# A change to a kernel

A Trainium2 kernel in Tile. Each change is traced through the code before it is run; then its result is given, and at the end why.

## The inputs

From the reference program:

~~~python
D_MODEL = 2048
BATCH = 1
SEQ = 256
DEPTH = 1
MLA_HEADS = 8
MLA_NOPE = 128
MLA_ROPE = 64
MLA_QK = MLA_NOPE + MLA_ROPE
MLA_V = 128
Q_LORA = 512
KV_LORA = 256
ROPE_THETA = 10000.0
Q_BLOCK = 128
ML_HEADS = 8
ML_DQK = 128
ML_DV = 128
ML_CONV = 4
ML_CHUNK = 64
F_BIAS_LO = 3.0
F_BIAS_HI = 6.0
MLA_W = MLA_HEADS * MLA_V
ML_W = ML_HEADS * ML_DV
N_GROUPS = 4
EXP_PER_GROUP = 8
N_EXPERTS = N_GROUPS * EXP_PER_GROUP
TOP_K = 2
D_FF_EXPERT = 512
EPS = 1e-6
IN_SIZES = (Q_LORA, KV_LORA, MLA_ROPE, 2 * ML_HEADS * ML_DQK, ML_HEADS * ML_DV, ML_W, ML_HEADS, ML_HEADS, D_MODEL, D_MODEL)
IN_COLS = Q_LORA + KV_LORA + MLA_ROPE + 2 * ML_HEADS * ML_DQK + ML_HEADS * ML_DV + ML_W + 2 * ML_HEADS + 2 * D_MODEL
kernel_name = "hybrid_mla_mlstm_hmoe_adaln"
~~~

The reference program's inputs, by name, type and shape:

~~~text
x: float32 [1, 256, 2048]
c: float32 [1, 2048]
positions: int32 [1, 256]
w_ada: float32 [1, 2048, 12288]
b_ada: float32 [1, 12288]
norm_mix_g: float32 [1, 2048]
w_in: float32 [1, 2048, 9040]
q_a_norm_g: float32 [1, 512]
w_uq: float32 [1, 512, 1536]
kv_a_norm_g: float32 [1, 256]
w_ukv: float32 [1, 256, 2048]
q_norm_g: float32 [1, 192]
k_norm_g: float32 [1, 192]
conv_w: float32 [1, 4, 2048]
conv_b: float32 [1, 2048]
b_mlstm_gates: float32 [1, 2, 8]
mlstm_norm_g: float32 [1, 1024]
w_proj_a: float32 [1, 1024, 2048]
w_proj_b: float32 [1, 1024, 2048]
w_out: float32 [1, 2048, 2048]
norm_ffn_g: float32 [1, 2048]
w_group: float32 [1, 2048, 4]
b_group: float32 [1, 4]
w_router: float32 [1, 2048, 32]
b_router: float32 [1, 32]
w_gate_e: float32 [1, 32, 2048, 512]
w_up_e: float32 [1, 32, 2048, 512]
w_down_e: float32 [1, 32, 512, 2048]
~~~

## The kernel

This version passes the check below. Parts that the changes do not touch are left out, as marked.

~~~python
from contextlib import ExitStack
import numpy as np
import concourse.bass as bass
import concourse.tile as tile
from concourse import mybir
from concourse._compat import with_exitstack
F32 = mybir.dt.float32
F32R = mybir.dt.float32r
I32 = mybir.dt.int32
U32 = mybir.dt.uint32
AF = mybir.ActivationFunctionType
ALU = mybir.AluOpType
AX = mybir.AxisListType
PSUM = bass.MemoryType.PSUM
P = 128
T = 256
D = 2048
KT = D // P
H = 8
EPS = 1e-6
# ... lines 21 to 41 stand in the diff
ADA_SKIP = 12
HEAD_N = 7 + HEAD_QK
WHOLE = 8
def _slots(*spec):
    out, n = {}, 0
    for name, w in spec:
        out[name] = slice(n, n + w)
        n += w
    return out, n
COLS, NCOLS = _slots(("b_ada", 96), ("mix_g", 16), ("qa_g", 4), ("kva_g", 2), ("qn_g", 1), ("qr_g", 1), ("kn_g", 1),
                     ("kr_g", 1), ("conv_w", 64), ("conv_b", 16), ("ml_g", 8), ("ffn_g", 16), ("gate_b", 16),
                     ("route_b", 36), ("inv", 1), ("cond", 16))
CONST, NCONST = _slots(("ident", 128), ("ustrict", 128), ("iota1", 128), ("giota", 32), ("eiota", 32),
                       ("ltmask", 32), ("static", 32), ("ecol", 1), ("scol", 1))
MASKS, NMASKS = _slots(("causal", 128), ("mask_st", 384), ("upper", 256), ("rot", 128), ("dup", 128), ("sel8", 64), ("sel2", 8))
DENSE = 0
HEAVY = [("dense", 0)]
LIGHT = [("stack", r, 4) for r in (3, 7, 11)] + [("stack", 1, 2)] + [("stack", r, 4) for r in (15, 19, 23)]
LAST = ("stack", 27, 4)
@with_exitstack
# ... lines 62 to 68 stand in the diff
    big = ctx.enter_context(tc.tile_pool(name="big", bufs=9))
    w4 = ctx.enter_context(tc.tile_pool(name="w4", bufs=W4))
    gx = ctx.enter_context(tc.tile_pool(name="gx", bufs=8))
    def bank(name):
# ... lines 73 to 78 stand in the diff
        return x.rearrange("p a t -> p (a t)")
    def by2(x):
        return x.rearrange("p (a t) -> p a t", t=T)
    xs = keep.tile([P, KT, T], F32, name="xs")
    cols = keep.tile([P, NCOLS], F32, name="cols")
    const = keep.tile([P, NCONST], F32, name="const")
    mod = keep.tile([P, 96], F32, name="mod")
    gs = keep.tile([P, 2, KT], F32, name="gs")
# ... lines 87 to 96 left out
    def con(name, a=0, b=None, p1=P):
        s = CONST[name]
        return const[:p1, s.start + a:(s.stop if b is None else s.start + b)]
    ident = con("ident")
    crow = u8("crow")
    nc.sync.dma_start(crow[0:1], c)
    for i in range(2):
        nc.sync.dma_start(xs[:, 8 * i:8 * i + 8], xT[:, 8 * i:8 * i + 8])
# ... lines 105 to 107 left out
    cond = u8("cond")
    for i in range(4):
        s = slice(i * 512, (i + 1) * 512)
        b = bank("cb")
        pe.matmul(b, ones[0:1], crow[0:1, s], start=True, stop=True)
        act.activation(cond[:, s], b, AF.Silu)
    pool.memset(lg, NEG)
    vec.tensor_scalar(bada1, col("b_ada", 0, 96), 1.0, None, op0=ALU.add)
    def ada(i):
        raw = u8("raw")
        nc.sync.dma_start(raw, w_ada[i])
        vec.scalar_tensor_tensor(raw, raw, 1.0, cond, op0=ALU.mult, op1=ALU.mult, accum_out=mod[:, i:i + 1])
    def ada_bias(a, b):
        vec.tensor_tensor(mod[:, a:b], mod[:, a:b], col("b_ada", a, b - a), op=ALU.add)
    def ada_gain(which, k0, k1, base, g):
        s = slice(base + k0, base + k1)
        if k1 - k0 == 1:
            vec.tensor_scalar(gs[:, which, k0:k1], mod[:, s], bada1[:, s], col(g, k0), op0=ALU.add, op1=ALU.mult)
        else:
            vec.tensor_tensor(gs[:, which, k0:k1], mod[:, s], bada1[:, s], op=ALU.add)
            vec.tensor_tensor(gs[:, which, k0:k1], gs[:, which, k0:k1], col(g, k0, k1 - k0), op=ALU.mult)
# ... lines 129 to 134 stand in the diff
    masks = a1.tile([P, NMASKS], F32, name="masks")
    def msk(name, a=0, b=None, p1=P):
        s = MASKS[name]
        return masks[:p1, s.start + a:(s.stop if b is None else s.start + b)]
# ... lines 139 to 145 stand in the diff
        return by2(t2(name, dt))
    def split(raw):
        n = raw.shape[-1]
        both = w8("whl", F32R)
        hi, lo = both[:, :n], both[:, 1024:1024 + n]
        keep = tc.keep_in_program_order if pinned else lambda x: x
        keep(act.activation(hi, raw, AF.Copy))
        keep(vec.tensor_tensor(lo, raw, hi.bitcast(F32), op=ALU.subtract))
        return hi, lo
    pinned = []
    def split_act(src, name, make=None):
        hi, lo = [make(name + x, "tx" + x, F32R) if make else pair(name + x, F32R) for x in "hl"]
        act.activation(hi, src, AF.Copy)
        vec.tensor_tensor(lo, src, hi.bitcast(F32), op=ALU.subtract)
        return hi, lo
    def mm3(out, wh, wl, xh, xl, first, last):
        pe.matmul(out, wh, xh, start=first, stop=False)
        pe.matmul(out, wh, xl, start=False, stop=False)
        pe.matmul(out, wl, xh, start=False, stop=last)
    ssum = bank("ssum")
    for i in range(8):
        sq = pair("sq")
        act.activation(sq, xs[:, 2 * i:2 * i + 2], AF.Square)
        for j in range(2):
            pe.matmul(ssum[:, :T], ones, sq[:, j], start=i + j == 0, stop=i + j == 8)
    rstd = t2("rstd")
    rsqrt(rstd[:, :T], ssum[:, :T], D)
    hh = [u8("hh", F32R).rearrange("p (k t) -> p k t", t=T) for _ in range(2)]
    hl = [u8("hl", F32R).rearrange("p (k t) -> p k t", t=T) for _ in range(2)]
# ... lines 175 to 179 left out
    ada_done = {47: lambda: ada_bias(32, 48), 79: lambda: ada_gain(1, 0, KT, 64, "ffn_g"),
                63: lambda: ada_bias(48, 64), 95: lambda: ada_bias(80, 96)}
    side, pend = [], []
    ticks, headless = [0], [False, 0]
    def step():
        while side:
            try:
                next(side[0])
                return
            except StopIteration:
                side.pop(0)
    def tick():
# ... lines 192 to 195 left out
        if headless[1] > ADA_SKIP and rest_ada and (ticks[0] * ADA_NUM) // ADA_DEN > ((ticks[0] - 1) * ADA_NUM) // ADA_DEN:
            i = rest_ada.pop(0)
            ada(i)
            ada_done.get(i, lambda: None)()
    def emit():
        w, fn, after = pend.pop(0)
# ... lines 202 to 205 left out
    def push(raw, fn, after=None):
        pend.append((split(raw), fn, after))
        if len(pend) > 1:
            emit()
    def flush():
        while pend:
            emit()
    def load(src):
        raw = u8("raw")
        nc.sync.dma_start(raw, src)
        return raw
    def push_block(raw, out, kt, xh, xl, after=None):
        for h in range(kt // 8):
            def fn(wh, wl, h=h):
                for k in range(8):
                    n = h * 8 + k
                    s = slice(k * P, (k + 1) * P)
                    mm3(out, wh[:, s], wl[:, s], xh(n), xl(n), n == 0, n == kt - 1)
            push(raw[:, h * 1024:(h + 1) * 1024], fn, after if h == kt // 8 - 1 else None)
    def evac(src, name, gain=None):
        t = t2(name)
        if gain:
            act.activation(t, src, AF.Identity, scale=col(gain))
        else:
            act.activation(t, src, AF.Copy)
        return by2(t)
    def square(src):
        t = t2("sq")
        act.activation(t, src, AF.Square)
        return by2(t)
    hb = [bank("hb") for _ in range((HEAD_N + 1) // 2)]
    hblk = [hb[i // 2][:, (i % 2) * T:(i % 2 + 1) * T] for i in range(HEAD_N)]
    part = {}
    def half_pair(src, half, after):
        raw = load(src[half])
        b = bank("hp")
        for i in range(2):
            push_block(raw[:, i * 1024:(i + 1) * 1024], b[:, i * T:(i + 1) * T], 8, lambda k: hhk(k + 8 * half),
                       lambda k: hlk(k + 8 * half), (lambda: after(b)) if i else None)
    def v_half(nh, half, after):
        vb = [bank("vb") for _ in range(2)]
        for g in range(2):
            raw = load(w_mlv[nh, 2 * half + g])
            for q in range(2):
                def fn(wh, wl, n0=g * 4 + q * 2):
                    for j in range(2):
                        n = n0 + j
                        k = n + 8 * half
                        ns = slice(j * 512, j * 512 + 512)
                        for tt in range(2):
                            ts = slice(tt * P, (tt + 1) * P)
                            pe.matmul(vb[tt], hhk(k)[:, ts], wh[:, ns], start=n == 0, stop=False)
                            pe.matmul(vb[tt], hlk(k)[:, ts], wh[:, ns], start=False, stop=False)
                            pe.matmul(vb[tt], hhk(k)[:, ts], wl[:, ns], start=False, stop=n == 7)
                push(raw[:, q * 1024:(q + 1) * 1024], fn, (lambda: after(vb)) if g == 1 and q == 1 else None)
            yield
# ... lines 262 to 268 stand in the diff
        def after(bs):
            for key, b in zip(keys, bs if isinstance(bs, list) else [bs]):
                vec.tensor_tensor(part[key], b, part[key], op=ALU.add)
            if then:
                then()
        return after
    def first_halves():
        for i in range(6):
            half_pair(w_half[i], 0, keep_part(("qk", i)))
            yield
        for nh in range(2):
            yield from v_half(nh, 0, keep_part(("v", nh, 0), ("v", nh, 1)))
# ... lines 281 to 283 left out
    trig = t2("trig")
    cs, sn = trig[:, :T], trig[:, T:]
    def rope_tables():
        pi = a2.tile([P, T], I32, name="pi", tag="t2")
        nc.sync.dma_start(pi, pos.to_broadcast([P, T]))
        pf = t2("pf")
# ... lines 290 to 292 left out
        kq, uq = t2("kq"), t2("uq")
# ... lines 294 to 302 left out
    cq, sqc, ckv, nar, qk = [], [], [], [], [None] * 8
    def conv(i, src):
        if qk[i // 2] is None:
            qk[i // 2] = pairx("qk", "txh")
        t = qk[i // 2]
        y = t[:, i % 2]
        act.activation(y, src, AF.Identity, bias=col("conv_b", i), scale=col("conv_w", 48 + i))
        for s in (1, 2, 3):
            vec.scalar_tensor_tensor(y[:, s:], src[:, :T - s], col("conv_w", 16 * (3 - s) + i), y[:, s:],
# ... lines 312 to 314 left out
    def head_out():
        cq.extend(evac(hb[i], "cq") for i in range(2))
        ckv.append(evac(hb[2], "ckv"))
        nar.append(t2("nar"))
        act.activation(nar[0][:, :T], hblk[6], AF.Copy)
        sqc.extend(square(hb[i]) for i in range(3))
        yield
        tc.keep_in_program_order(act.activation(trig, trig, AF.Sin))
# ... lines 323 to 345 left out
        for i, (src, g, rr) in enumerate(((cq[0], "qa_g", r[:, :T]), (cq[1], "qa_g", r[:, :T]), (ckv[0], "kva_g", r[:, T:]))):
# ... lines 347 to 352 left out
    vv, kro = [], []
# ... lines 354 to 381 left out
        if which not in stat:
# ... lines 383 to 396 left out
    def q_gemm():
        for ch in (2, 0, 1):
            raw = load(w_uq[ch])
            for half in range(2):
                b = bank("qb")
                def fn(wh, wl, b=b):
                    for j in range(2):
                        for k in range(4):
                            s = slice(j * 512 + k * P, j * 512 + (k + 1) * P)
                            xh, xl = cn[k // 2]
# ... lines 407 to 417 left out
    def k_rope():
        kb = bank("kb")
        pe.matmul(kb[:, :T], msk("dup", p1=64), nar[0][0:64, :T], start=True, stop=True)
        kd = t2("kd")
        vec.tensor_scalar(kd[:, :T], kb[:, :T], col("kr_g"), None, op0=ALU.mult)
        act.activation(kd[:, T:], kb[:, :T], AF.Square)
        kro.append(None)
        kro.append(kd[:, T:])
# ... lines 426 to 429 left out
    def qk_scale():
        rqf = rq.rearrange("p a h -> p (a h)")
        act.activation(rqf, stat["q"][:, 0:16], AF.Sqrt, bias=epsc, scale=1.0 / 192)
        row = a2.tile([8, T], F32, name="rrow", tag="t2")
        act.activation(row, stat["k"][:8, :T], AF.Sqrt, bias=epsc[:8], scale=1.0 / 192)
        vec.reciprocal(rqf, rqf)
        vec.tensor_scalar(rqf, rqf, SC, None, op0=ALU.mult)
        vec.reciprocal(row, row)
        yield
        act.activation(sel2, msk("sel2", p1=40), AF.Copy)
# ... lines 440 to 452 left out
    def kv_gemm():
        xh, xl = cn[2]
        raw = load(w_ukv[0])
        for half in range(2):
            bs = [bank("kb") for _ in range(2)]
            def fn(wh, wl, bs=bs):
                for i in range(4):
                    for k in range(2):
                        s = slice(i * 256 + k * P, i * 256 + (k + 1) * P)
                        mm3(bs[i // 2][:, (i % 2) * T:(i % 2 + 1) * T], wh[:, s], wl[:, s], xh[:, k], xl[:, k], k == 0, k == 1)
            def after(bs=bs, half=half):
                for i in range(2):
                    s = square(bs[i])
                    kn[2 * half + i] = evac(bs[i], "kn", "kn_g")
                    side.append(head_stat("k", 2 * half + i, s, kro[1]))
            push(raw[:, half * 1024:(half + 1) * 1024], fn, after)
        raw = load(w_ukv[1])
        for nh in range(2):
            vb = [bank("vb") for _ in range(2)]
            def fn(wh, wl, vb=vb):
                for k in range(2):
                    ns = slice(k * 512, k * 512 + 512)
                    for tt in range(2):
                        ts = slice(tt * P, (tt + 1) * P)
                        pe.matmul(vb[tt], xh[:, k, ts], wh[:, ns], start=k == 0, stop=False)
                        pe.matmul(vb[tt], xl[:, k, ts], wh[:, ns], start=False, stop=False)
                        pe.matmul(vb[tt], xh[:, k, ts], wl[:, ns], start=False, stop=k == 1)
# ... lines 480 to 486 stand in the diff
            push(raw[:, nh * 1024:(nh + 1) * 1024], fn, after)
    def vslice(v, st, h):
        return v[h // 4][st][:, (h % 4) * P:(h % 4 + 1) * P]
    oT = [None] * 4
    def score(out, h, ts, ns):
        pr = h // 2
        pe.matmul(out, qn[pr][:, h % 2, ts], kn[pr][:, h % 2, ns], start=True, stop=False)
        pe.matmul(out, qr[pr // 2][:, pr % 2, ts], kr[pr][:, h % 2, ns], start=False, stop=True)
    def softmax(s, h0, nh, w, tt):
        sv = s.rearrange("p (h w) -> p h w", w=w)
        mx = a1.tile([P, 8], F32, name="mx", bufs=4)
        vec.tensor_reduce(mx[:, :nh], sv, axis=AX.X, op=ALU.max)
        vec.scalar_tensor_tensor(mx[:, :nh], mx[:, :nh], -1.0, rq[:, tt, h0:h0 + nh], op0=ALU.mult, op1=ALU.mult)
        for h in range(nh):
            act.activation(sv[:, h], sv[:, h], AF.Exp, bias=mx[:, h:h + 1], scale=rq[:, tt, h0 + h:h0 + h + 1],
                           accum_out=mx[:, 4 + h:5 + h])
        vec.reciprocal(mx[:, 4:4 + nh], mx[:, 4:4 + nh])
        vec.tensor_tensor(sv, sv, mx[:, 4:4 + nh, None].to_broadcast([P, nh, w]), op=ALU.mult)
        return sv
    def attend():
        for quad in range(2):
            sb = bank("sb")
            for i in range(4):
                score(sb[:, i * P:(i + 1) * P], quad * 4 + i, slice(0, P), slice(0, P))
            s = t2("sm")
            vec.tensor_tensor(s.rearrange("p (h w) -> p h w", w=P), sb.rearrange("p (h w) -> p h w", w=P),
                              msk("causal")[:, None, :].to_broadcast([P, 4, P]), op=ALU.add)
# ... lines 514 to 516 left out
            for pr in range(2):
                hp = quad * 2 + pr
                sb = bank("sb")
                for i in range(2):
                    score(sb[:, i * T:(i + 1) * T], hp * 2 + i, slice(P, T), slice(0, T))
                s = t2("sm")
                sv, bv = by2(s), by2(sb)
                act.activation(sv[:, :, 0:P], bv[:, :, 0:P], AF.Copy)
                vec.tensor_tensor(sv[:, :, P:T], bv[:, :, P:T], msk("causal")[:, None, :].to_broadcast([P, 2, P]), op=ALU.add)
                p1.append(softmax(s, hp * 2, 2, T, 1))
                yield
            yield
            for pr in range(2):
                hp = quad * 2 + pr
                pts = []
                for i in range(2):
# ... lines 533 to 536 left out
                    pt = t2("pt")
                    act.activation(pt[:, :384], pb[:, :384], AF.Copy)
                    pts.append(pt)
                yield
                ob = bank("ob")
                for i in range(2):
                    h = hp * 2 + i
                    pt = pts[i]
                    pe.matmul(ob[:, i * T:(i + 1) * T], vslice(vv, 0, h), pt[:, :T], start=True, stop=False)
# ... lines 546 to 550 left out
        for nh in range(2):
# ... lines 552 to 556 left out
    def ml_gates():
        li = a1.tile([P, 2, 8], F32, name="li")
        lf = a1.tile([P, 6, 16], F32, name="lf")
        gb = bank("gb")
# ... lines 561 to 563 left out
        gv = gb.rearrange("p (a c) -> p a c", c=P)
# ... lines 565 to 572 left out
        vec.tensor_scalar(u, e, 1.0, None, op0=ALU.add)
# ... lines 574 to 576 left out
        vec.tensor_tensor(d, d, u, op=ALU.mult)
        vec.tensor_tensor(l, l, d, op=ALU.subtract)
        vec.tensor_scalar(f, f, 0.0, None, op0=ALU.min)
        vec.tensor_tensor(nlf, l, f, op=ALU.subtract)
# ... lines 581 to 598 left out
        sc = [a2.tile([8, 384], F32, name=f"sc{i}", tag="t2") for i in range(2)]
# ... lines 600 to 619 left out
    def ml_heads():
        acol, m = ml["acol"], ml["m"]
        db = bank("db")
        for h in range(H):
# ... lines 624 to 630 left out
            dd = t2("dd")
# ... lines 632 to 647 left out
        dn = a2.tile([8, T], F32, name="dn", tag="t2")
# ... lines 649 to 651 left out
        dn = split_rows(dn)
# ... lines 653 to 677 left out
    def wide_gemm(srcs, name, xh, xl, after):
        bs = [bank(name) for _ in range(2)]
        last = 4 * len(srcs) - 1
        for g, src in enumerate(srcs):
            raw = load(src)
            for q in range(2):
# ... lines 684 to 691 left out
                push(raw[:, q * 1024:(q + 1) * 1024], fn, (lambda: after(bs)) if 4 * g + 2 * q + 1 == last else None)
    firsts, n_first = first_halves(), 0
    for k in range(KT):
        ada(16 + k)
        ada(k)
        raw = u8("raw")[:, :HEAD_N * P]
        nc.sync.dma_start(raw, w_head[k])
# ... lines 699 to 702 left out
        if k == KT - 1:
# ... lines 704 to 706 left out
        hp = t2("hp")
        vec.scalar_tensor_tensor(hp[:, :T], xs[:, k], gs[:, 0, k:k + 1], rstd[:, :T], op0=ALU.mult, op1=ALU.mult)
        if k < WHOLE:
            h = hp[:, T:]
            act.activation(h, hp[:, :T], AF.Identity, bias=mod[:, k:k + 1])
            for j in range(HEAD_N):
                pe.matmul(hblk[j], raw[:, j * P:(j + 1) * P], h, start=k == 0 and j % 2 == 0, stop=False)
            act.activation(hhk(k), h, AF.Copy)
            vec.tensor_tensor(hlk(k), h, hhk(k).bitcast(F32), op=ALU.subtract)
# ... lines 716 to 718 left out
        act.activation(hhk(k), hp[:, :T], AF.Identity, bias=mod[:, k:k + 1])
        vec.scalar_tensor_tensor(hlk(k), hp[:, :T], mod[:, k:k + 1], hhk(k).bitcast(F32), op0=ALU.add, op1=ALU.subtract)
        for j0, j1 in ((0, 6), (6, HEAD_N)):
            def fn(wh, wl, j0=j0, j1=j1, k=k):
                for j in range(j0, j1):
                    s = slice((j - j0) * P, (j - j0 + 1) * P)
                    mm3(hblk[j], wh[:, s], wl[:, s], hhk(k), hlk(k), k == 0 and j % 2 == 0,
                        k == KT - 1 and (j % 2 == 1 or j == HEAD_N - 1))
            push(raw[:, j0 * P:j1 * P], fn, after_head if k == KT - 1 and j1 == HEAD_N else None)
        while n_first < 14 * (k - 7) // 8:
            next(firsts)
            n_first += 1
    for _ in firsts:
        pass
    for i in range(6):
        half_pair(w_half[i], 1, add_part(("qk", i), then=lambda i=i: side.append(conv_pair(i))))
# ... lines 735 to 738 left out
    side += [qk_scale(), ml_gates(), attend()]
    def gate_out(pr):
        def then():
            so[pr] = part["o", pr]
            act.activation(so[pr], so[pr], AF.Sigmoid)
        return add_part(("o", pr), then=then)
    for pr in range(4):
        half_pair(w_half[6 + pr], 1, gate_out(pr))
    flush()
    side.append(ml_heads())
    mixed, gated, mxs = [None] * 4, [None] * 4, [None] * 8
# ... lines 750 to 756 stand in the diff
    def turn_over(nh):
        for j in range(2):
            b = bank("mt")
            for i in range(2):
                for tt in range(2):
                    o = i * T + tt * P
                    pe.transpose(b[:, o:o + P], gated[nh][tt][:, (2 * j + i) * P:(2 * j + i + 1) * P], ident)
            mxs[2 * nh + j] = split_act(by2(b), "mx")
    def proj(i):
        nh = i % 4
        src, w = (oT, w_pa) if i < 4 else (hm, w_pb)
        def after(bs):
            store = mixed if i < 4 else gated
            for tt in range(2):
                t = store[nh][tt]
                vec.tensor_tensor(t, bs[tt], t, op=ALU.mult)
                if i >= 4:
                    vec.tensor_tensor(t, t, mixed[nh][tt], op=ALU.add)
            if i >= 4:
                turn_over(nh)
        if nh == 0:
            while src[3] is None:
                step()
        wide_gemm([w[nh, g] for g in range(2)], "pjb", pick(src, 0), pick(src, 1), after)
    for i in range(8 + GATE_AHEAD):
        if i < 8:
            gate(i)
        if i >= GATE_AHEAD:
            proj(i - GATE_AHEAD)
    def slab(e, w, ch):
        return w[bass.ds(e, 1), ch].rearrange("a p k -> p (a k)")
    def expert_slab(r, w, ch):
# ... lines 789 to 820 stand in the diff
            else:
                cw = bank("cw")
                pe.matmul(cw[:, :T], sel_w(), weights(), start=True, stop=True)
                wt = s2("wt")
                act.activation(wt[:, :T], cw[:, :T], AF.Copy)
            for f in range(4):
                g, dst = gb[f][:, :T], at[f // 2][:, (f % 2) * T:(f % 2 + 1) * T]
                bc = bias[:, 4 * u + f:4 * u + f + 1]
                y = wt[:, T:] if u else dst
                act.activation(bc, gb[f][:, T:T + 1], AF.Copy)
                vec.tensor_tensor(y, g, rstd2, op=ALU.mult)
                if u == 0:
                    act.activation(dst, y, AF.Silu, bias=bc)
# ... lines 834 to 866 stand in the diff
    nc.scalar.dma_start(wr, w_rt)
    accs = t2("accs")
# ... lines 869 to 887 stand in the diff
    for n in range(KT):
        b = bank("wo")
        def after(b=b, n=n):
            vec.scalar_tensor_tensor(xs[:, n], b[:, :T], mod[:, 32 + n:33 + n], xs[:, n], op0=ALU.mult, op1=ALU.add)
            sq = t2("sq") if n else accs
# ... lines 893 to 917 stand in the diff
    rsqrt(rstd2, sb2[:, :T], D)
# ... lines 919 to 925 stand in the diff
    vec.tensor_scalar(lsb, lsb, lcol, None, op0=ALU.add)
    tb = bank("tb")
    for tt in range(2):
        for i, x in ((0, lsb), (2, rstd2[:36])):
# ... lines 930 to 966 stand in the diff
            for tt in range(2):
                for i in range(4):
                    pe.transpose(rb[tt][:, i * P:(i + 1) * P], xs[:, 4 * q + i, tt * P:(tt + 1) * P], ident)
            s = slice(q * 512, (q + 1) * 512)
            keep = tc.keep_in_program_order if pinned else lambda x: x
            keep(act.activation(xr[0][:, s], rb[0], AF.Copy))
            keep(vec.tensor_copy(xr[1][:, s], rb[1]))
            yield
    R = {}
    def router():
        tv = tb[:, 0:T].rearrange("p (a c) -> p a c", c=P)
        rb = col("route_b", 0, 36)
        vec.tensor_tensor(lg[:, :, 0:4], tv[:, :, 0:4], rb[:, None, 0:4].to_broadcast([P, 2, 4]), op=ALU.add)
        vec.tensor_tensor(lg[:, :, 8:40], tv[:, :, 4:36], rb[:, None, 4:36].to_broadcast([P, 2, 32]), op=ALU.add)
        rcol = small("rcol", [P, 2])
        act.activation(rcol, tb[:, T:].rearrange("p (a c) -> p a c", c=P)[:, :, 0], AF.Copy)
        R["rcol"] = rcol
        work = s2("work")
        parts, n = [], 0
        for shape in ((2, 2, 32), (2, 32), (2, 32), (2, 32), (2, 2, 8), (2, 2, 8), (2, 8), (2, 8)):
            w = int(np.prod(shape))
            pat = "p (a b c) -> p a b c" if len(shape) == 3 else "p (a b) -> p a b"
            parts.append(work[:, n:n + w].rearrange(pat, **dict(zip("abc", shape))))
# ... lines 990 to 1015 left out
        rank = small("rank", [32, 1])
        perm = small("perm", [32, 32])
# ... lines 1018 to 1020 left out
        vec.scalar_tensor_tensor(rk[:, 32:64], cnt[:, 0:32], cnt[:, 32:33], rk[:, 0:32], op0=ALU.is_gt, op1=ALU.add,
                                 accum_out=rank)
        vec.tensor_scalar(perm, con("eiota", p1=32), rank, None, op0=ALU.is_equal)
# ... lines 1024 to 1055 left out
        qT = small("qT", [32, 2, T])
# ... lines 1057 to 1069 left out
        R.update(qs=qs, qT=qT, perm=perm)
# ... lines 1071 to 1074 left out
        vec.tensor_scalar(cap, rank, 3.0, 32.0, op0=ALU.is_lt, op1=ALU.mult)
# ... lines 1076 to 1089 left out
        R.update(spill=spill, permo=permo)
        yield
    reg = {}
    def expert(r):
        if r not in reg:
            reg[r] = nc.sync.value_load(R["order"][0:1, r:r + 1], min_val=0, max_val=NE - 1)
        return reg[r]
    routed = {}
    def used(r):
        if r not in routed:
            routed[r] = nc.sync.value_load(R["order"][0:1, 32 + r:33 + r], min_val=0, max_val=2 * T) != 0
        return routed[r]
    def store(i):
        nc.sync.dma_start(outT[:, 4 * i:4 * i + 4], xs[:, 4 * i:4 * i + 4])
    def accumulate(d, src):
        vec.scalar_tensor_tensor(xs[:, d], src, mod[:, 80 + d:81 + d], xs[:, d], op0=ALU.mult, op1=ALU.add)
    def prep(r0, E):
        C = P // E
        qs = R["qs"]
        G = s2("G")
        gt = [G[:, tt * P:(tt + 1) * P] for tt in range(2)]
        gw = [G[:, T + tt * P:T + (tt + 1) * P] for tt in range(2)]
        for tt in range(2):
            g3 = gt[tt].rearrange("p (e s) -> p e s", e=E)
            vec.tensor_tensor(g3, qs[:, 0, tt, r0:r0 + E, None].to_broadcast([P, E, C]),
                              con("iota1", 0, C)[:, None, :].to_broadcast([P, E, C]), op=ALU.is_equal)
            vec.tensor_tensor(gw[tt].rearrange("p (e s) -> p e s", e=E), g3,
                              qs[:, 1, tt, r0:r0 + E, None].to_broadcast([P, E, C]), op=ALU.mult)
            vec.tensor_scalar(gt[tt], gt[tt], R["rcol"][:, tt:tt + 1], None, op0=ALU.mult)
        cb = bank("cb")
        for tt in range(2):
            pe.transpose(cb[:, tt * P:(tt + 1) * P], gw[tt], ident)
        gT = s2("gT", F32R)
        wc = mo.tile([P, 1], F32, name="wc", bufs=3)
        vec.tensor_reduce(wc, cb[:, :T], axis=AX.X, op=ALU.add)
        vec.tensor_scalar(gT[:, :T], cb[:, :T], 0.0, None, op0=ALU.is_gt)
        xg = u8("xg")
        for q in range(4):
            b = bank("xb")
            for i in range(4):
                k = 4 * q + i
                for tt in range(2):
                    pe.matmul(b[:, i * P:(i + 1) * P], xr[tt][:, k * P:(k + 1) * P], gt[tt], start=tt == 0, stop=tt == 1)
            dst = xg[:, q * 512:(q + 1) * 512]
            for i in range(4):
                k, ks = 4 * q + i, slice(i * P, (i + 1) * P)
                if i % 2:
                    vec.tensor_scalar(dst[:, ks], b[:, ks], gs[:, 1, k:k + 1], mod[:, 48 + k:49 + k], op0=ALU.mult, op1=ALU.add)
                else:
                    act.activation(dst[:, ks], b[:, ks], AF.Identity, bias=mod[:, 48 + k:49 + k], scale=gs[:, 1, k:k + 1])
        return xg, gT, wc
    pre = {}
    def together(calls):
        head = calls[-1]()
        with tc.issue_after(head.ins):
            for call in calls[:-1]:
                call()
    def stack(r0, E, last):
        C = P // E
        xg, gT, wc = pre[r0]
        ranks = range(r0, r0 + E)
        gu = [bank("gu") for _ in range(2)]
        def packed(out, x, k, ws, cut, first, stop):
            def one(j):
                return lambda: pe.matmul(out[j * C:(j + 1) * C, :], x[:, k * P + j * C:k * P + (j + 1) * C], ws[j][:, cut],
                                         start=first, stop=stop)
            return [one(j) for j in range(E)]
        for m in range(8):
            ch = 4 * (m % 2) + m // 2
            u, k0 = ch // 4, 4 * (ch % 4)
            ws = [fetch_used(expert_slab(n, w_gu, ch), n) for n in ranks]
            calls = []
            for i in range(4):
                k = k0 + i
                calls.append(packed(gu[u], xg, k, ws, slice(i * 512, (i + 1) * 512), k == 0, k == KT - 1))
# ... lines 1165 to 1169 left out
        s = s2("s")
        act.activation(s, gu[0], AF.Silu)
        vec.scalar_tensor_tensor(s, gu[1], wc, s, op0=ALU.mult, op1=ALU.mult)
# ... lines 1173 to 1176 left out
        aT = s2("aT")
        act.activation(aT, ab, AF.Copy)
        def finish(ch, yb, parts=1):
            yh, yl = s2("yh", F32R), s2("yl", F32R)
            for i in range(parts):
                s = slice(i * 512 // parts, (i + 1) * 512 // parts)
                act.activation(yh[:, s], yb[:, s], AF.Copy)
                vec.tensor_tensor(yl[:, s], yb[:, s], yh[:, s].bitcast(F32), op=ALU.subtract)
            return ch, yh, yl
        def combine(ch, yh, yl):
            for pr in range(2):
                ob = bank("ob")
                for i in range(2):
                    ds_ = slice((2 * pr + i) * P, (2 * pr + i + 1) * P)
                    o = ob[:, i * T:(i + 1) * T]
                    pe.matmul(o, yh[:, ds_], gT[:, :T], start=True, stop=False)
                    pe.matmul(o, yl[:, ds_], gT[:, :T], start=False, stop=True)
                for i in range(2):
                    accumulate(4 * ch + 2 * pr + i, ob[:, i * T:(i + 1) * T])
# ... lines 1196 to 1202 stand in the diff
            together(calls[0])
            for group in calls[1:3]:
                for call in group:
                    call()
            if final:
                for n, slot in zip(ranks, ws):
                    nc.sync.dma_start(slot[:, 3 * 512:], expert_slab(n, w_dn, ch)[:, 3 * 512:], cond=used(n))
                combine(*done)
                done = None
# ... lines 1212 to 1215 left out
            if done:
                combine(*done)
            done = finish(ch, yb, 2 if final else 1)
            if final:
                assert streams[0] is None
                for i in range(3):
                    store(i)
            yield E
        combine(*done)
        if last:
            store(3)
    route, tiles = router(), x1_rows()
    for what in FIRST:
# ... lines 1229 to 1235 stand in the diff
        pass
    pinned.clear()
# ... lines 1238 to 1244 stand in the diff
        for i in range(-1 if gen else 0, len(units)):
            if i >= 0:
                if not ready(units[i]):
                    pre[units[i][1]] = prep(*units[i][1:])
                gen = unit(units[i])
            for what in gen:
                if what != "act":
                    yield what
                else:
                    if i + 1 < len(units) and not ready(units[i + 1]):
                        pre[units[i + 1][1]] = prep(*units[i + 1][1:])
                    yield "act"
# ... lines 1257 to 1264 stand in the diff
            i = 1 - i
        got = next(streams[i], None)
# ... lines 1267 to 1279 stand in the diff
            for _ in stream([LAST]):
                pass
            for k in range(4):
                store(k)
        n_spill = nc.values_load(R["spill"][0:1, 32:33], min_val=0, max_val=NE - 1)
        with tc.For_i(0, n_spill, 1) as i:
# ... lines 1286 to 1299 stand in the diff
_TWO_PI = 2.0 * np.pi
C1 = 6.28125
C2 = float(np.float32(np.floor((_TWO_PI - C1) * 2.0 ** 21) / 2.0 ** 21))
C3 = float(np.float32(_TWO_PI - C1 - C2))
def _constants():
    k = np.zeros((P, NCONST), np.float32)
    m = np.zeros((P, NMASKS), np.float32)
# ... lines 1307 to 1332 left out
    st = np.where(e == DENSE, -1.0e6, 0.0)
# ... lines 1334 to 1337 left out
def _layout(v):
# ... lines 1339 to 1347 left out
    part = [w_in[:, o[i]:o[i + 1]] for i in range(10)]
    cq, ckv, kpe, mqk, mlv, mlo, mi, mf, ga, gb = part
    gap = np.zeros((D, 24), w_in.dtype)
    head = np.concatenate([cq, ckv, kpe, mi, gap, mf, gap, mqk[:, :P * HEAD_QK]], 1).reshape(KT, P, HEAD_N * P)
# ... lines 1352 to 1356 left out
    blk = np.concatenate([wide(ga), wide(gb)], 0)
# ... lines 1358 to 1365 left out
    gu = np.concatenate([f("w_gate_e")[0], f("w_up_e")[0]], 2)
    gu = gu.reshape(NE, 4, 4, P, 2, 512).transpose(0, 4, 1, 3, 2, 5).reshape(NE, 8, P, 2048)
    dn = f("w_down_e")[0].reshape(NE, 4, P, 4, 512).transpose(0, 3, 2, 1, 4).reshape(NE, 4, P, 2048)
# ... lines 1369 to 1409 left out
def kernel(**inputs):
# ... lines 1411 to 1413 left out
    arrays, args = {}, []
    for name, a in _layout(inputs).items():
        a = np.ascontiguousarray(a)
        arrays[f"in_{name}_dram"] = a
        args.append(nc.dram_tensor(f"in_{name}_dram", a.shape, mybir.dt.from_np(a.dtype), kind="ExternalInput").ap())
    args.append(nc.dram_tensor("out_0_dram", (P, KT, T), F32, kind="ExternalOutput").ap())
# ... lines 1420 to 1424 left out
~~~

## The check

Each version is built for the chip and then run in the instruction-level simulator with its race detector on. The run must end, and the outputs must be finite and agree with the reference within bounds. A version can fail by a data race, a semaphore race, a deadlock, NaN or inf, wrong values, a read of memory that it has not written, or a refusal by the build. The simulator fills memory that was never written with NaN and refuses most reads of bytes that still belong to an earlier tile. Tile gives a tile its slot at its first write; tiles of one tag take their slots in the order in which the code first writes them, while other ready work may be reordered; a deadlock over slots is found when the kernel is built. The race detector takes semaphore waits and drains, with what follows from them, as order. Queue order serves between TensorE's matmuls and transposes, except in the row-tile case below; on another engine it does not order a compute instruction's write after an earlier compute instruction's read, whatever the distance. It also counts as data races, when nothing orders them, two engines on one PSUM bank and 32-partition quadrant, reads included; two matmuls from different row tiles of one tiling mode into one bank and quadrant; and two Pool instructions in which different Q7 cores both read or both write the same 16 partitions, the cores being counted from each operand's start partition. A wait on an engine's compute instruction covers its earlier compute instructions. Most reads of SBUF or PSUM bytes last written under another tensor's name are refused, padding included.

## Change 1, to the kernel above

~~~diff
--- before.py
+++ after.py
@@ -21,21 +21,16 @@
 NE = 32
 NEG = -1.0e30
 HEAD_QK = 4
-A2_BUFS = 25
+A2_BUFS = 21
 B2 = 10
-SKIP = [0, 1]
-BIG2 = 4
-FIRST_RING = 6
+SKIP = [1, 2]
+BIG2 = 3
+FOR_XG = (0, 7)
 EARLY = (1, 1)
-AHEAD2 = 6
-AHEAD_B = 2
-TURN0 = 0
+BEFORE = 6
 FIRST = "prrrtrtrtrtr"
-HTURN = [1, 1]
 HEAVY_SHARE = 0.2
 W4 = 3
-AHEAD = 6
-AH0 = 0
 ADA_NUM = 2.9
 ADA_DEN = 7
 GATE_AHEAD = 4
@@ -62,7 +57,17 @@
 def decoder_layer_kernel(ctx, tc, xT, c, pos, cols_d, const_d, mask_d, w_ada, w_head, w_half, w_blk, w_mlv, w_pa, w_pb, w_out,
                          w_uq, w_ukv, w_rt, w_gu, w_dn, outT):
     nc = tc.nc
-    act, vec, pe, pool = nc.scalar, nc.vector, nc.tensor, nc.gpsimd
+    act, vec, pool = nc.scalar, nc.vector, nc.gpsimd
+    in_order = []
+    class pe:
+        @staticmethod
+        def matmul(*args, **kw):
+            ins = nc.tensor.matmul(*args, **kw)
+            return tc.keep_in_program_order(ins) if in_order else ins
+        @staticmethod
+        def transpose(*args, **kw):
+            ins = nc.tensor.transpose(*args, **kw)
+            return tc.keep_in_program_order(ins) if in_order else ins
     ctx.enter_context(tc.manual_schedule(engines={mybir.EngineType.SP}))
     keep = ctx.enter_context(tc.tile_pool(name="keep", bufs=1))
     psum = ctx.enter_context(tc.tile_pool(name="psum", bufs=8, space=PSUM))
@@ -73,6 +78,9 @@
         return psum.tile([P, 512], F32, name=name, tag="bank")
     def u8(name, dt=F32):
         return big.tile([P, 2048], dt, name=name, tag="u8")
+    def v8(name, dt=F32):
+        return late[0].tile([P, 2048], dt, name=name, tag="u8b")
+    late = []
     def w8(name, dt=F32):
         return w4.tile([P, 2048], dt, name=name, tag="w8")
     def flat(x):
@@ -129,6 +137,9 @@
     def rsqrt(out, ssum, n):
         act.activation(out, ssum, AF.Ln, bias=epsc, scale=1.0 / n)
         act.activation(out, out, AF.Exp, scale=-0.5)
+    heads = ExitStack()
+    gl = heads.enter_context(tc.tile_pool(name="gl", bufs=8, side="right"))
+    gv = heads.enter_context(tc.tile_pool(name="gv", bufs=4, side="right"))
     phase_a = ExitStack()
     a1 = phase_a.enter_context(tc.tile_pool(name="a1", bufs=1))
     a2 = phase_a.enter_context(tc.tile_pool(name="a2", bufs=A2_BUFS))
@@ -139,7 +150,7 @@
     def t2(name, dt=F32):
         return a2.tile([P, 512], dt, name=name, tag="t2")
     def tx(name, which, dt=F32):
-        return gx.tile([P, 516], dt, name=name, tag=which)
+        return (gl if which == "txl" else gx).tile([P, 516], dt, name=name, tag=which)
     def pairx(name, which, dt=F32):
         return by2(tx(name, which, dt)[:, :512])
     def pair(name, dt=F32):
@@ -262,7 +273,12 @@
     def keep_part(*keys):
         def after(bs):
             for key, b in zip(keys, bs if isinstance(bs, list) else [bs]):
-                part[key] = t2("part") if key[0] == "qk" else tx("part", "txl")[:, :512]
+                if key[0] != "qk":
+                    part[key] = tx("part", "txl")[:, :512]
+                elif key[1] < 4:
+                    part[key] = gv.tile([P, 512], F32, name="part", tag="vv")
+                else:
+                    part[key] = t2("part")
                 act.activation(part[key], b, AF.Copy)
         return after
     def add_part(*keys, then=None):
@@ -480,7 +496,7 @@
             def after(vb=vb):
                 row = []
                 for tt in range(2):
-                    v = t2("vv")
+                    v = gv.tile([P, 512], F32, name="vv", tag="vv")
                     act.activation(v, vb[tt], AF.Copy)
                     row.append(v)
                 vv.append(row)
@@ -750,7 +766,7 @@
     def gate(i):
         store, nh = (mixed, i) if i < 4 else (gated, i - 4)
         def after(bs):
-            store[nh] = [t2("mx") for _ in range(2)]
+            store[nh] = [t2("mx") if i < 4 else gv.tile([P, 512], F32, name="gx", tag="vv") for _ in range(2)]
             for s, b in zip(store[nh], bs):
                 act.activation(s, b, AF.Sigmoid)
         wide_gemm([w_blk[i, g] for g in range(4)], "ga", hhk, hlk, after)
@@ -789,32 +805,23 @@
         return slab(expert(r), w, ch)
     def load_expert(e, w, ch):
         if isinstance(e, int):
-            n = ch + (0 if w is w_gu else 8)
-            return ahead[n] if n < len(ahead) else fetch(w[e, ch])
-        return fetch(slab(e, w, ch))
-    def ahead1(gen):
-        prev = None
-        for item in gen:
-            if prev is not None:
-                yield prev
-            prev = item
-        yield prev
-    def dense(e, sel_w, weights, xh, xl):
-        W = T + 2
-        def gu(u):
+            return ahead[ch + (0 if w is w_gu else 8)]
+        return (fetch if loose[0] else next_slot)(slab(e, w, ch))
+    loose = [False]
+    def dense(e, sel_w, weights, xg, freed=lambda: None):
+        W = T + 1
+        for u in range(2):
+            gb = [bank("gu") for _ in range(4)]
             for ch in range(4):
                 raw = load_expert(e(), w_gu, 4 * u + ch)
-                for a in range(2):
-                    yield 4 * ch + 2 * a, split(raw[:, a * 1024:(a + 1) * 1024])
-        for u in range(2):
-            gb = [bank("gu") for _ in range(4)]
-            for k0, (wh, wl) in ahead1(gu(u)):
-                for k in (k0, k0 + 1):
+                for i in range(4):
+                    k = 4 * ch + i
                     for f in range(4):
-                        s = slice((k - k0) * 512 + f * P, (k - k0) * 512 + (f + 1) * P)
-                        mm3(gb[f][:, :W], wh[:, s], wl[:, s], xh[k // 2][:, k % 2, :W], xl[k // 2][:, k % 2, :W],
-                            k == 0, k == KT - 1)
-                yield 0.5
+                        pe.matmul(gb[f][:, :W], raw[:, i * 512 + f * P:i * 512 + (f + 1) * P], xg[k // 2][:, k % 2, :W],
+                                  start=k == 0, stop=k == KT - 1)
+                    if i == 3:
+                        freed()
+                    yield 0.25
             if u == 0:
                 at = [s2("at") for _ in range(2)]
                 bias = mo.tile([P, 8], F32, name="bias", bufs=2)
@@ -834,33 +841,24 @@
                 else:
                     vec.scalar_tensor_tensor(dst, y, bc, dst, op0=ALU.add, op1=ALU.mult)
                     vec.tensor_tensor(dst, dst, wt[:, :T], op=ALU.mult)
-        for f2 in range(2):
-            t = at[f2]
-            th, tl = s2("ath", F32R), s2("atl", F32R)
-            act.activation(th, t, AF.Copy)
-            vec.tensor_tensor(tl, t, th.bitcast(F32), op=ALU.subtract)
-            at[f2] = (th, tl)
         yield "act"
-        def dn():
-            for ch in range(4):
-                raw = load_expert(e(), w_dn, ch)
-                for a in range(2):
-                    yield 2 * ch + a, split(raw[:, a * 1024:(a + 1) * 1024])
-        for n, (wh, wl) in ahead1(dn()):
-            if n % 2 == 0:
-                bs = [bank("dd") for _ in range(2)]
-            for d in range(4):
-                o = bs[d // 2][:, (d % 2) * T:(d % 2 + 1) * T]
-                for j in range(2):
-                    f = (n % 2) * 2 + j
-                    s = slice(j * 512 + d * P, j * 512 + (d + 1) * P)
-                    fs = slice(j * T, (j + 1) * T)
-                    mm3(o, wh[:, s], wl[:, s], at[n % 2][0][:, fs], at[n % 2][1][:, fs], f == 0 and d % 2 == 0,
-                        f == 3 and d % 2 == 1)
-            if n % 2:
+        for ch in range(4):
+            raw = load_expert(e(), w_dn, ch)
+            bs = [bank("dd") for _ in range(2)]
+            for f in range(4):
                 for d in range(4):
-                    accumulate(2 * (n - 1) + d, bs[d // 2][:, (d % 2) * T:(d % 2 + 1) * T])
-            yield 0.5
+                    pe.matmul(bs[d // 2][:, (d % 2) * T:(d % 2 + 1) * T], raw[:, f * 512 + d * P:f * 512 + (d + 1) * P],
+                              at[f // 2][:, (f % 2) * T:(f % 2 + 1) * T], start=f == 0 and d % 2 == 0,
+                              stop=f == 3 and d % 2 == 1)
+                if f == 3:
+                    freed()
+                    for d in range(4):
+                        accumulate(4 * ch + d, bs[d // 2][:, (d % 2) * T:(d % 2 + 1) * T])
+                yield 0.25
+    heads.close()
+    right = ctx.enter_context(tc.tile_pool(name="right", bufs=3, side="right", reuse_waits="tile"))
+    def x8(name, dt=F32):
+        return right.tile([P, 2048], dt, name=name, tag="x8")
     while len(rest_ada) > 16:
         tick()
     wr = a1.tile([P, KT * 36], F32, name="wr")
@@ -869,19 +867,19 @@
     lb = bank("lb")
     last = {}
     ahead = []
-    def prefetch(how=load):
+    KINDS = [u8] * 3 + [x8] * 3 + [u8] * 6
+    def prefetch(make=u8):
         n = len(ahead)
-        ahead.append(how(w_gu[DENSE, n] if n < 8 else w_dn[DENSE, n - 8]))
-    xgh, xgl = [], []
-    def split_ffn(n, x, xg):
+        ahead.append(make("raw"))
+        nc.sync.dma_start(ahead[n], w_gu[DENSE, n] if n < 8 else w_dn[DENSE, n - 8])
+    xgs = []
+    def scaled(n, x):
+        if n % 2 == 0:
+            xgs.append(tx("xg", "txh").rearrange("p (k t) -> p k t", t=T + 2))
+        xg = xgs[-1][:, n % 2]
         vec.tensor_scalar(xg[:, :T], x[:, :T], gs[:, 1, n:n + 1], None, op0=ALU.mult)
-        pool.tensor_copy(xg[:, T:T + 2], mod[:, 48 + n:49 + n].to_broadcast([P, 2]))
-        if n % 2 == 0:
-            xgh.append(tx("xgh", "txh", F32R).rearrange("p (k t) -> p k t", t=T + 2))
-            xgl.append(tx("xgl", "txl", F32R).rearrange("p (k t) -> p k t", t=T + 2))
-        hi, lo = [x[-1][:, n % 2, :T + 2] for x in (xgh, xgl)]
-        act.activation(hi, xg[:, :T + 2], AF.Copy)
-        vec.tensor_tensor(lo, xg[:, :T + 2], hi.bitcast(F32), op=ALU.subtract)
+        pool.tensor_copy(xg[:, T:T + 1], mod[:, 48 + n:49 + n])
+        return xg
     def logit(n, xg):
         yield
         pe.matmul(lb[:36, :T + 1], wr[:, n * 36:(n + 1) * 36], xg[:, :T + 1], start=n == 0, stop=n == KT - 1)
@@ -893,25 +891,29 @@
             act.activation(sq[:, :T], xs[:, n], AF.Square)
             if 0 < n < KT - 1:
                 pool.tensor_tensor(accs[:, :T], accs[:, :T], sq[:, :T], op=ALU.add)
-            xg = t2("xg")
-            split_ffn(n, xs[:, n], xg)
             last[0] = sq
-            side.append(logit(n, xg))
+            side.append(logit(n, scaled(n, xs[:, n])))
             if n == KT - 4:
                 tc.keep_in_program_order(act.activation(warm, epsc, AF.Ln))
         push_block(load(w_out[n]), b[:, :T], KT, pick(mxs, 0), pick(mxs, 1), after)
-        if n >= KT - AHEAD + AH0:
-            prefetch()
+        if n >= KT - 9:
+            prefetch(KINDS[n - KT + 9])
     flush()
     first = dense(lambda: DENSE, lambda: con("ident", DENSE, DENSE + 1, p1=32).to_broadcast([32, P]),
-                  lambda: R["qT"][:, 1], xgh, xgl)
+                  lambda: R["qT"][:, 1], xgs, lambda: freed())
     while rest_ada:
         tick()
-    while len(ahead) < AHEAD2:
-        prefetch()
-    started = 0.0
+    while len(ahead) < 12:
+        prefetch(KINDS[len(ahead)])
+    through = [0]
+    ring = [w8] * W4 + [v8] * (BIG2 - 2)
+    def freed():
+        i = through[0]
+        through[0] += 1
+        if i not in FOR_XG:
+            ring.append(KINDS[i])
     for _ in range(EARLY[0]):
-        started += next(first)
+        next(first)
     sb2 = bank("ss2")
     pe.matmul(sb2[:, :T], ones, accs[:, :T], start=True, stop=False)
     pe.matmul(sb2[:, :T], ones, last[0][:, :T], start=False, stop=True)
@@ -919,7 +921,7 @@
     while side:
         step()
     for _ in range(EARLY[1]):
-        started += next(first)
+        next(first)
     act.activation(lcol, lb[:36, T:T + 1], AF.Copy)
     lsb = t2("lsb")[:36, :T]
     vec.tensor_tensor(lsb, lb[:36, :T], rstd2[:36], op=ALU.mult)
@@ -930,37 +932,34 @@
             pe.transpose(tb[:, (i + tt) * P:(i + tt) * P + 36], x[:, tt * P:(tt + 1) * P], con("ident", 0, 36, p1=36))
     phase_a.close()
     mo = ctx.enter_context(tc.tile_pool(name="mo", bufs=1, reuse_waits="tile"))
-    big2 = ctx.enter_context(tc.tile_pool(name="big2", bufs=BIG2, reuse_waits="tile"))
+    late.append(ctx.enter_context(tc.tile_pool(name="big2", bufs=BIG2, reuse_waits="tile")))
     b2 = ctx.enter_context(tc.tile_pool(name="b2", bufs=B2, reuse_waits="tile"))
     def s2(name, dt=F32):
         return b2.tile([P, 512], dt, name=name, tag="t2b")
-    def v8(name, dt=F32):
-        return big2.tile([P, 2048], dt, name=name, tag="u8b")
-    turn = [TURN0] + HTURN
     def fetch(src):
-        turn[0] += 1
-        raw = v8("rawb") if (turn[0] * turn[1]) // turn[2] > ((turn[0] - 1) * turn[1]) // turn[2] else u8("raw")
+        raw = v8("rawb")
         nc.sync.dma_start(raw, src)
         return raw
-    ring = []
-    room, borrowed = [u8] * FIRST_RING, []
+    borrowed = []
+    def next_slot(src, cond=None, cut=None):
+        slot = ring.pop(0)
+        if slot in (u8, v8, w8, x8):
+            make, slot, cond = slot, slot("ring"), None
+            if make is not u8:
+                borrowed.append(slot)
+            assert cut is None
+        ring.append(slot)
+        s = slice(0, cut)
+        if cond is None:
+            nc.sync.dma_start(slot, src)
+        else:
+            nc.sync.dma_start(slot[:, s], src[:, s], cond=cond())
+        return slot
     def fetch_used(src, rank, cut=None):
-        if room:
-            make = room.pop(0)
-            ring.append(make("ring"))
-            if make is not u8:
-                borrowed.append(ring[-1])
-            nc.sync.dma_start(ring[-1], src)
-            return ring[-1]
-        ring.append(ring.pop(0))
-        s = slice(0, cut)
-        nc.sync.dma_start(ring[-1][:, s], src[:, s], cond=used(rank))
-        return ring[-1]
+        return next_slot(src, lambda: used(rank), cut)
     def small(name, shape, dt=F32):
         return mo.tile(shape, dt, name=name)
     xr = [v8("xr") for _ in range(2)]
-    for _ in range(AHEAD_B):
-        prefetch(fetch)
     def x1_rows():
         for q in range(4):
             rb = [bank("rb") for _ in range(2)]
@@ -1196,7 +1195,6 @@
         done = None
         for ch in range(4):
             final = last and ch == 3
-            assert not (final and room)
             ws = [fetch_used(expert_slab(n, w_dn, ch), n, 3 * 512 if final else None) for n in ranks]
             yb = bank("yb")
             calls = [packed(yb, aT, f, ws, slice(f * 512, (f + 1) * 512), f == 0, f == 3) for f in range(4)]
@@ -1229,7 +1227,7 @@
         if what == "p":
             pinned.append(1)
         elif what == "f":
-            started += next(first)
+            next(first)
         else:
             next(route if what == "r" else tiles, None)
     for _ in (*route, *tiles):
@@ -1238,7 +1236,7 @@
     def unit(u):
         if u[0] == "dense":
             r = u[1]
-            return dense(lambda: expert(r), lambda: R["perm"][:, r:r + 1].to_broadcast([32, P]), lambda: R["qT"][:, 1], xgh, xgl)
+            return dense(lambda: expert(r), lambda: R["perm"][:, r:r + 1].to_broadcast([32, P]), lambda: R["qT"][:, 1], xgs)
         return stack(u[1], u[2], u is LIGHT[-1])
     def stream(units, gen=None):
         ready = lambda u: u[0] == "dense" or u[1] in pre
@@ -1257,8 +1255,12 @@
     heavy, light = stream(HEAVY, first), stream(LIGHT)
     n_light = 12.0 * sum(u[2] for u in LIGHT)
     n_heavy = HEAVY_SHARE * n_light
-    streams, total, done = [heavy, light], (n_heavy, n_light), [started, 0.0]
-    forced, later = [], [v8] * 2 + [w8] * W4
+    for _ in range(BEFORE):
+        next(first)
+    pre[LIGHT[0][1]] = prep(*LIGHT[0][1:])
+    in_order.append(1)
+    streams, total, done = [heavy, light], (n_heavy, n_light), [0.0, 0.0]
+    forced = []
     while any(streams):
         i = forced.pop(0) if forced else int(done[0] / total[0] > done[1] / total[1])
         if not streams[i]:
@@ -1267,13 +1269,11 @@
         if got == "act":
             forced = [1 - i] * SKIP[i]
         elif got:
-            done[i] += got
-            if i == 1 and done[1] == 4 * FIRST_RING / 2:
-                room.append(u8)
-            if not streams[0] and later:
-                room.append(later.pop(0))
+            done[i] += got * (2 if i == 0 and through[0] == 12 else 1)
         else:
             streams[i] = None
+        if not streams[0]:
+            in_order.clear()
     ring[:] = [slot for slot in ring if not any(slot is b for b in borrowed)]
     with tc.If(nc.values_load(R["spill"][0:1, 33:34], min_val=0, max_val=2 * T + NE) != 0):
         with tc.If(nc.values_load(R["order"][0:1, 32 + LAST[1]:33 + LAST[1]], min_val=0, max_val=2 * T) != 0):
@@ -1286,14 +1286,14 @@
             e = nc.sync.value_load(R["spill"][0:1, bass.ds(i, 1)], min_val=0, max_val=NE - 1)
             which = s2("which")[:32, :P]
             vec.tensor_copy(which, R["permo"][:, bass.ds(i, 1)].to_broadcast([32, P]))
-            del xgh[:], xgl[:]
+            del xgs[:]
+            loose[0] = True
             for k in range(KT):
                 tb = bank("tb")
                 for tt in range(2):
                     pe.transpose(tb[:, tt * P:(tt + 1) * P], xr[tt][:, k * P:(k + 1) * P], ident)
-                xg = s2("xg")
-                split_ffn(k, tb, xg)
-            for _ in dense(lambda: e, lambda: which, lambda: R["qT"][:, 0], xgh, xgl):
+                scaled(k, tb)
+            for _ in dense(lambda: e, lambda: which, lambda: R["qT"][:, 0], xgs):
                 pass
             for k in range(4):
                 store(k)
~~~

### Trace

1. Hunks in order.
 - Constants: `A2_BUFS` 25→21, `BIG2` 4→3, `SKIP = [1, 2]`, `FOR_XG = (0, 7)`, `BEFORE = 6`.
 - `pe` becomes a wrapper that pins matmuls and transposes once `in_order` is set.
 - `v8` moves up and reads `late[0]`.
 - New right-side pools: `gl` (8 × 516 fp32, tag `txl`) and `gv` (4 × 512, tag `vv`).
 - `part` for qk 0–3, the `vv` tiles and gates 4–7 move to `gv`.
 - `dense` takes plain fp32 weights, with `freed`.
 - `heads.close()`, then pool `right` (3 × 2048, tag `x8`).
 - `KINDS`, `scaled`, and a `ring` of makers and tiles through `next_slot`.
 - Scheduling loop and spill loop adjusted.

2. Space, phase A. `a2` loses 4 × 2048 = 8192 bytes and `gv` adds 8192. `txl` moves sides: 8 × 2080 = 16640, each tile's 2064 bytes being padded to a multiple of 32. The net is zero.
 Later, `right` takes 24576 where `txl` took 16640, which is +7936, and `big2` loses 8192. The net is −256 bytes, so no growth.

3. `scaled` writes `xg[:, :T]` on VectorE and `xg[:, T:T+1]` on GpSimd, from SBUF `mod`. In the spill loop VectorE reads PSUM `tb`, which is legal.
 Column 257 is never written. Is it read? `dense` has `W = T + 1` and `logit` reads `:T + 1`, so columns 0..256 only. All eight `xgs` tiles fit the eight `txh` slots. That closes on the slice bounds.

4. Matmul in `dense`: one 257-column fp32 output per bank, four banks, `start=k == 0`, `stop=k == 15`.
 In the down part two groups share a bank: d=0 starts, while d=1 has `start` false. The Trainium skill's PSUM page says the first clear covers the whole bank, and a later matmul overwrites where the bit is clear. For f=0 the order is d=0,1,2,3, so d=1 overwrites and f=1..3 accumulate. Values hold, and full fp32 operands replace the split products.

5. `gv` slots. Order of first writes: qk parts 0–3 (4), `vv` (4), gates 4..7 (8 tiles). Can 8 gate tiles sit in 4 slots?
 With `GATE_AHEAD = 4`, gate(6) is emitted before proj(4), whose `turn_over(0)` releases the first pair. So the Sigmoids of gates 6 and 7 must wait for proj(4), while holding 2 + 2 `ga` banks.
 Does proj(4) need anything behind them? It needs `hm`, `mixed[0]`, `gated[0]`, `u8` and `w8`. Splits on ACT are not pinned here (`pinned` is empty until the router), and TensorE is not pinned (`in_order` is empty), so other ready work passes the blocked Sigmoids.
 Four banks remain for `pjb`, `mt` and the heads. proj(2) and proj(3) drain on their own. The bank use inside `ml_heads` is partly left out, so a small doubt remains there.

6. `t2` with 21 slots: `mixed` holds 8. Each `turn_over` adds 4 and each projection releases 2, so the totals run 12, 10, 14, 12, 16, 14, 18, 16. The peak of 18 fits.

7. `heads.close()`. Is all use of `gl` and `gv` traced by then? `push` leaves one entry in `pend`; after proj(7) no `flush()` stands before the close. So the last matmuls and the `after` that multiplies `gated[3]` and calls `turn_over(3)` are traced after it, at the first push of the `w_out` loop.
 Who reuses the bytes? Only `x8`, first written by `prefetch(KINDS[3])` at n = 10; `KINDS[0..2]` at n = 7..9 are `u8`. The late readers are traced at n = 0, ahead of any new write. Tile's release of a tile depends on all its accessors, and the new pool waits per tile, so the DMA is ordered after them. A builder that refuses a tile of a closed pool would change this; no printed line shows such a refusal.

8. `u8` count. The first dense expert holds indices 0–2 and 6–11, nine tiles in nine slots; 3–5 are `x8`. `EARLY` 2 + `BEFORE` 6 = 8 yields, two chunks, so `freed` has run for 0 and 1. Index 0 is kept for `xg`, so the first `prep` has a slot. The ring is w8 ×3, v8, u8 = 5 makers, enough for four `ws`. `v8`: two `xr` plus one is 3 slots.

9. Second `xg`: with TensorE pinned, it finds a slot if it comes after `freed` for index 7. Totals are 312 and 62.4, so heavy runs while done[0] ≤ done[1]/5. The yield lines of the gate/up loop are left out; taking E per trip, seven light yields give 28/5 = 5.6, and heavy stops at 5.75, that is 23 + 8 = 31 yields. After the eighth, heavy makes its 32nd, past `freed` for index 7, then "act", which forces one light turn. The light "act" and its `prep` come after. The slot exists in PE order.

10. Can a light fetch overwrite a chunk of the rank-0 expert still being read? By then the ring holds 4 + 10 = 14. A chunk spans three gaps between its four groups. Heavy counts 0.5 per yield and light 0.8 equivalent, so at most one light turn per gap, 3 × 4 = 12 pops. The slot returns only at the 14th pop. Closed by 12 < 14.

11. Conditional loads: the first use of a maker sets `cond = None`, so the whole slot is written once, and later skipped loads leave finite data of the same tile. `cut` meets only tiles in the last trip, as all makers have been popped by then. `assert streams[0] is None`: heavy's whole work is about 10 + 24 = 34 of 62.4, done well before light's end.

12. After the streams, `ring` keeps the `u8` tiles: indices 1, 2, 6, 8, 9, 10, 11, seven of them. With two `xg` this is nine. The spill loop sets `loose[0]` and fetches through `v8`, whose third slot was last read by the streams.

13. Pinned PE and banks: heavy 4, light `gu` 2, `cb` and `xb` 1 each make 8. Evacuations of `gb` read only `gb` and `rstd2`, so no cycle shows.

14. Forecast: no certain fault follows from the printed lines. The riskiest new access is the use of `gated[3]` and `hm` after `heads.close()`; it is closed by `x8` being first written at n = 10, behind accesses traced at n = 0. The gate tiles waiting in `gv` come second. A pass is expected, with some risk of a build refusal or a slot deadlock.

Verdict before the run: it passes the check (chance of passing: 66 in 100).

### Result

The version passed the check. It also gave the right result on a Trainium2 chip.

## Why change 1 passed

A near version deadlocked:

~~~text
DeadlockException: Deadlock detected!
Tile rawb_7317 (needed by I-7318, InstDMACopy from kernel.py::940) is waiting for a slot of tag 'u8b' of pool 'big2' (bufs=3); all of that tag's slots are held by ring_6565, xr_6279, xr_6280.
If the tiles on a line above must be live at the same time, raise bufs= for their tag or give some of them another tag.
  line 1417, in kernel: with tile.TileContext(nc) as tc:
~~~

From that version to this one:

~~~diff
--- before.py
+++ after.py
@@ -807,5 +807,6 @@
         if isinstance(e, int):
             return ahead[ch + (0 if w is w_gu else 8)]
-        return fetch(slab(e, w, ch))
+        return (fetch if loose[0] else next_slot)(slab(e, w, ch))
+    loose = [False]
     def dense(e, sel_w, weights, xg, freed=lambda: None):
         W = T + 1
@@ -909,5 +910,5 @@
     def freed():
         i = through[0]
-        through[0] += 1; print("freed", i)
+        through[0] += 1
         if i not in FOR_XG:
             ring.append(KINDS[i])
@@ -941,19 +942,20 @@
         return raw
     borrowed = []
-    def fetch_used(src, rank, cut=None):
+    def next_slot(src, cond=None, cut=None):
         slot = ring.pop(0)
-        new = slot in (u8, v8, w8, x8)
-        if new:
-            make, slot = slot, slot("ring")
+        if slot in (u8, v8, w8, x8):
+            make, slot, cond = slot, slot("ring"), None
             if make is not u8:
                 borrowed.append(slot)
+            assert cut is None
         ring.append(slot)
-        if new:
-            assert cut is None
-            zz = nc.sync.dma_start(slot, src); print("dma", zz.ins.name, make.__name__, rank)
+        s = slice(0, cut)
+        if cond is None:
+            nc.sync.dma_start(slot, src)
         else:
-            s = slice(0, cut)
-            nc.sync.dma_start(slot[:, s], src[:, s], cond=used(rank))
+            nc.sync.dma_start(slot[:, s], src[:, s], cond=cond())
         return slot
+    def fetch_used(src, rank, cut=None):
+        return next_slot(src, lambda: used(rank), cut)
     def small(name, shape, dt=F32):
         return mo.tile(shape, dt, name=name)
@@ -1268,5 +1270,5 @@
             forced = [1 - i] * SKIP[i]
         elif got:
-            done[i] += got
+            done[i] += got * (2 if i == 0 and through[0] == 12 else 1)
         else:
             streams[i] = None
@@ -1286,4 +1288,5 @@
             vec.tensor_copy(which, R["permo"][:, bass.ds(i, 1)].to_broadcast([32, P]))
             del xgs[:]
+            loose[0] = True
             for k in range(KT):
                 tb = bank("tb")
~~~

The slots of `u8b` are where it could most easily have broken: `BIG2 = 3`, the two `xr` tiles are read by `prep` all through the light stream, and the one `v8` maker in `ring` takes the third.

The rank-0 heavy expert still has twelve chunks to load. `return (fetch if loose[0] else next_slot)(slab(e, w, ch))` draws them from `ring`, since `loose[0]` is False until the spill loop, so no fourth `u8b` tile is asked for during the streams.

The near version had `return fetch(slab(e, w, ch))`, which makes a `rawb` tile by `v8("rawb")`. Its message shows this: `rawb_7317` waits for `u8b` with `bufs=3`, held by `ring_6565`, `xr_6279` and `xr_6280`. Line 940 is the `dma_start` in `fetch`, and the version that passed still uses `fetch` in the spill loop, so the blocked call is a load of the rank-0 expert. The ring tile is refilled and read until the streams end, and SP is under `manual_schedule`, so the blocked load stands before the accesses that would free a slot.

In the spill loop `fetch` returns, after `ring[:] = [...]` has dropped the borrowed tiles. The rule, that a tile waits while all slots of its tag are held, comes from the message. The build of the near version ended in this deadlock, so nothing of it reached a chip; this version gave the right result on one.

The trace in hindsight. Step 8 ("two `xr` plus one is 3 slots") with step 10, which loads rank 0 from `ring`, decided it. Neither asks what a load outside the ring would do, so the near fault is closed only by implication.

Step 5: "the Sigmoids of gates 6 and 7 must wait for proj(4)". proj(4) frees only `gated[0]`, two of the four `gv` slots; gate 7 needs proj(5).

Step 6 counts `mixed` and `mxs` only; `oT` is made in left-out lines, so 18 of 21 is not a full total. Its order is also reversed: `after` reads `mixed[nh]` for the last time before it calls `turn_over(nh)`, so these two run 6, 10, 8, 12, 10, 14, 12, 16 and peak at 16. Step 9 assumes E per trip in left-out lines, as it says.

Step 10's "at most one light turn per gap" is not true throughout. After a light "act", `SKIP[1]` forces two heavy turns, and two light turns can then fall in one gap. The E = 2 unit also counts only 0.4 per turn. So 12 pops is an estimate there, not a bound.

The other numbers recount, among them the 14 ring slots and 34 of 62.4. The pass settles steps 5, 6, 7 and 13: no build deadlock or refusal.

To carry over. When a change cuts a tag's `bufs` and lends its slots to a long-lived ring, list every call that still makes a tile of that tag while the ring and other lasting tiles are live, and check that each finds a slot.
